# A change to a kernel

A Trainium2 kernel in Tile for eight cores. Each change is traced through the code before it is run; then its result is given, and at the end why.

## The inputs

From the reference program:

~~~python
D_MODEL = 1024
BATCH = 1
SEQ = 512
DEPTH = 1
HEAD_DIM = 64
DIL_GROUPS = ((128, 1), (512, 4), (2048, 16))
A_HEADS_PER_GROUP = 4
A_HEADS = A_HEADS_PER_GROUP * len(DIL_GROUPS)
A_OUT = A_HEADS_PER_GROUP * HEAD_DIM
B_HEADS = 4
B_V_DIM = 2 * HEAD_DIM
B_OUT = B_HEADS * B_V_DIM
C_HEADS = 4
C_OUT = C_HEADS * HEAD_DIM
IDX_HEADS = 8
IDX_DIM = 64
TOPK_MAX = 256
D_FF = 2816
NUM_BUCKETS = 32
MAX_DISTANCE = 2048
BIAS_HEADS = A_HEADS + B_HEADS + C_HEADS
Q_BLOCK = 128
RMS_EPS = 1e-6
A_QKV_COLS = 3 * A_HEADS * HEAD_DIM
B_QK_COLS = 4 * B_HEADS * HEAD_DIM
B_V_COLS = B_HEADS * B_V_DIM
C_COLS = C_HEADS * HEAD_DIM + 2 * HEAD_DIM
IDX_COLS = IDX_HEADS * IDX_DIM + IDX_DIM + IDX_HEADS
GATE_COLS = 3 * D_MODEL
N_IN = A_QKV_COLS + B_QK_COLS + B_V_COLS + C_COLS + IDX_COLS + GATE_COLS
kernel_name = "hybrid_gated_dilated_diff_dsa_macaron"
_drawn_inputs = setup_float32
def setup_float32(seed: int = 0) -> dict:
    key = jax.random.key(0)
    ks = jax.random.split(key, 20)
    f32 = jnp.float32
    def dense(k, shape, fan_in):
        return jax.random.normal(k, shape, f32) * fan_in ** -0.5
    def gain(k, shape):
        return 1.0 + 0.05 * jax.random.normal(k, shape, f32)
    return {
        "x": jax.random.normal(ks[0], (BATCH, SEQ, D_MODEL), f32),
        "rel_bias": 0.5 * jax.random.normal(ks[1], (NUM_BUCKETS, BIAS_HEADS), f32),
        "ffn1_norm": gain(ks[2], (DEPTH, D_MODEL)),
        "ffn1_w_gate": dense(ks[3], (DEPTH, D_MODEL, D_FF), D_MODEL),
        "ffn1_w_up": dense(ks[4], (DEPTH, D_MODEL, D_FF), D_MODEL),
        "ffn1_w_down": dense(ks[5], (DEPTH, D_FF, D_MODEL), D_FF),
        "mix_norm": gain(ks[6], (DEPTH, D_MODEL)),
        "w_in": dense(ks[7], (DEPTH, D_MODEL, N_IN), D_MODEL),
        "qk_gain": gain(ks[8], (DEPTH, 3, 2, HEAD_DIM)),
        "diff_lambda": 0.1 * jax.random.normal(ks[9], (DEPTH, 4, HEAD_DIM), f32),
        "diff_out_norm": gain(ks[10], (DEPTH, B_V_DIM)),
        "w_branch_a": dense(ks[11], (DEPTH, A_OUT, D_MODEL), A_OUT),
        "w_branch_b": dense(ks[12], (DEPTH, B_OUT, D_MODEL), B_OUT),
        "w_branch_c": dense(ks[13], (DEPTH, C_OUT, D_MODEL), C_OUT),
        "w_out": dense(ks[14], (DEPTH, D_MODEL, D_MODEL), D_MODEL),
        "ffn2_norm": gain(ks[15], (DEPTH, D_MODEL)),
        "ffn2_w_gate": dense(ks[16], (DEPTH, D_MODEL, D_FF), D_MODEL),
        "ffn2_w_up": dense(ks[17], (DEPTH, D_MODEL, D_FF), D_MODEL),
        "ffn2_w_down": dense(ks[18], (DEPTH, D_FF, D_MODEL), D_FF),
    }
def setup_float32(seed=0):
    import zlib
    import numpy as np
    out = dict(_drawn_inputs(seed))
    spreads = {}
    factors = {'diff_lambda': 6.548, 'ffn2_norm': 3.155}
    for name, (base, spread) in spreads.items():
        noise = np.random.default_rng([zlib.crc32(name.encode()), seed]).standard_normal(out[name].shape)
        drawn = base * np.exp(spread * noise) if base else spread * noise
        out[name] = __import__('jax').numpy.asarray(drawn.astype(out[name].dtype))
    for name, factor in factors.items():
        out[name] = (out[name] * factor).astype(out[name].dtype)
    return out
def setup_inputs():
    return {k: jnp.asarray(v).astype(jnp.bfloat16) for k, v in setup_float32(0).items()}
~~~

## The kernel

This version passes the check below. Parts that the changes do not touch are left out, as marked.

~~~python
import math
import numpy as np
import ml_dtypes
import concourse.bass as bass
from concourse import mybir
AF = mybir.ActivationFunctionType
ALU = mybir.AluOpType
AX = mybir.AxisListType
BF = mybir.dt.bfloat16
F32 = mybir.dt.float32
CORES = ("core_a", "core_b", "hbm")
GROUP = [list(range(8))]
NEG = -30000.0
BIG = 3.0e38
EPS = 1e-6
# ... lines 16 to 46 left out
    for h2 in range(2):
# ... lines 48 to 61 left out
def kernel(tc, ins, outs):
    nc = tc.nc
    PE, DVE, ACT, POOL, SP = nc.tensor, nc.vector, nc.scalar, nc.gpsimd, nc.sync
    x, out = ins["x"], outs[0]
    def sync_dep(inst, on, why="order"):
        tc.add_manual_dep(
            inst.ins, on.ins.name,
            mybir.DependencyInfo(mybir.DependencyClass.Sync, mybir.DependencyReason.DATA), reason=why)
# ... lines 70 to 74 left out
    with tc.sbuf_pool(name="sb", bufs=1) as sb, tc.psum_pool(name="psum", bufs=6) as pp, \
            tc.manual_schedule(engines={ET.SP, ET.PE, ET.DVE, ET.Activation}):
        def ps(shape, dt=F32, name="ps", tag="ps", bufs=6):
            return pp.tile(shape, dt, name=name, tag=tag, bufs=bufs)
# ... lines 79 to 84 left out
        SP.dma_start(out=idt[:], in_=ctab[:, C_ID:C_ID + 128])
        grow = sb.tile([16, 128], BF, name="grow")
        DVE.memset(grow[:], 0.0)
        SP.dma_start(out=grow[0:8, :], in_=ins["ffn1_norm"][0].rearrange("(k p) -> k p", p=128))
        for t in range(2, 4):
            SP.dma_start(out=xt[:, t, :], in_=x[0, t * 128:(t + 1) * 128, :])
        perm = cst[:, C_PERM:C_PERM + 128]
        ident = idt[:]
        ident2 = cst[:, C_ID2:C_ID2 + 64]
# ... lines 94 to 97 left out
        mhalf = sb.tile([128, 8], F32, name="mhalf")
        DVE.memset(mhalf[:], -0.5)
        warm = sb.tile([128, 1], F32, name="warm")
        silu0 = ACT.activation(warm[:], mhalf[:, 0:1], AF.Silu)
        def load_ffn(n, eng, gate=None):
            wg = sb.tile([128, 8, 352], BF, name="wg" + n, tag="wg")
            wu = sb.tile([128, 8, 352], BF, name="wu" + n, tag="wu")
            wd = sb.tile([128, 3, 1024], BF, name="wd" + n, tag="wd")
            l = []
            for w_, nm in ((wg, "gate"), (wu, "up")):
                v = ins[f"ffn{n}_w_{nm}"][0].rearrange("(k p) f -> p k f", p=128)
                for h in range(2):
                    l.append(eng.dma_start(out=w_[:, 4 * h:4 * h + 4, :], in_=v[:, 4 * h:4 * h + 4, :]))
# ... lines 111 to 116 stand in the diff
        def load_cols(c0, n, name, tag=None):
            t_ = sb.tile([128, 8, n], BF, name=name, tag=tag or name)
            i_ = SP.dma_start(out=t_[:], in_=win[:, c0:c0 + n].rearrange("(k p) f -> p k f", p=128))
            return t_, i_
        SP.dma_start(out=cst[:], in_=ctab[:])
        rb = sb.tile([36, 25], BF, name="rb")
        oh = sb.tile([36, 1024], BF, name="oh", tag="f2k", bufs=4)
        rbl = sb.tile([32, 20], BF, name="rbl")
        SP.dma_start(out=rbl[:], in_=ins["rel_bias"][:, :])
        SP.dma_start(out=oh[:], in_=nc.inline_tensor(_onehot_table(), name="ohtab")[:])
        wI2, _ = load_cols(4096, 712, "wI2")
        gmix = sb.tile([128, 512], BF, name="gmix")
        gf2 = sb.tile([128, 512], BF, name="gf2")
        def view(a, dims):
# ... lines 131 to 138 stand in the diff
        xrow = x[0].rearrange("(a q) f -> a (q f)", q=16)
        for hf in range(2):
            SP.dma_start(out=xo[hf * 64:(hf + 1) * 64, :],
                         in_=view(xrow[bass.ds(pid, 25), hf * 512:(hf + 1) * 512], [[131072, 4], [1024, 16], [1, 512]]))
        dlr = sb.tile([128, 256], BF, name="dlr")
        SP.dma_start(out=dlr[:], in_=ins["diff_lambda"].rearrange("o a e -> o (a e)").to_broadcast([128, 256]))
        grow2 = sb.tile([16, 128], BF, name="grow2")
        DVE.memset(grow2[:], 0.0)
        qg = ins["qk_gain"][0].rearrange("b s e -> (b s) e")
        for h in range(2):
            SP.dma_start(out=grow2[0:6, h * 64:(h + 1) * 64], in_=qg)
        SP.dma_start(out=grow2[6:7, :], in_=ins["diff_out_norm"][:, :])
        xT = sb.tile([128, 8, 512], BF, name="xT", tag="tB")
        g1f = sb.tile([128, 16], F32, name="g1f")
        pg1 = ps([128, 16], BF)
# ... lines 154 to 157 left out
        for th in range(2):
            for kk in range(4):
                pt = ps([128, 2, 2, 128])
                for k in range(2):
                    for t in range(2):
                        c0 = (kk * 2 + k) * 128
                        PE.matmul(pt[:, k, t, :], lhsT=xt[:, 2 * th + t, c0:c0 + 128], rhs=ident, start=True, stop=True)
                for k in range(2):
                    kc = kk * 2 + k
                    o = xT[:, kc, th * 256:(th + 1) * 256]
                    i_ = pt[:, k].rearrange("p t c -> p (t c)")
# ... lines 169 to 173 left out
        for t in (1, 0, 3, 2):
# ... lines 175 to 177 left out
            else:
                DVE.scalar_tensor_tensor(junk[:], xt[:, t, :], 1.0, xt[:, t, :], op0=ALU.mult, op1=ALU.mult,
                                         accum_out=ssx[:, t:t + 1])
# ... lines 181 to 183 left out
        def x_scale():
            for t in range(4):
                dg = sb.tile([128, 128], BF, name="dgx", bufs=2)
# ... lines 187 to 189 left out
        def rs_piece(cc, rc, part, t):
            return cc.remote_dma_broadcast_einops(
                rc[:, t, :], part[:, t, :], remote_sem=cc.sems[t],
                rearrange="R (S q) f -> S (R q) f", sizes=dict(S=8))
        def ffn(rhs, rsb, w, stream, hook=None, table=None):
# ... lines 195 to 205 left out
            def gate(m):
                mm = MS[m][1]
                g_ = sb.tile([128, 512], F32, name="gs", tag="f2k", bufs=4)
# ... lines 209 to 238 left out
            with tc.collective(replica_groups=GROUP, shared_outs=[rc[:]], sems=4, stream=stream) as cc:
                for t in range(4):
# ... lines 241 to 245 left out
                    cc.wait_inc(cc.sems[t], inc, acquire=[rc[:, t, :]])
                trig = cc.last_trigger
            return rc, trig
        def rs_sum(rc, adds, ts=range(4), name="px"):
            px = ps([128, 512], name=name, tag="acc", bufs=2)
            for i, a in enumerate(adds):
                PE.matmul(px[:], lhsT=ident, rhs=a, start=i == 0, stop=False, skip_group_check=True)
            for t in ts:
                for hf in range(2):
                    PE.matmul(px[hf * 64:(hf + 1) * 64, :], lhsT=cst[:, C_SEL + t * 64:C_SEL + (t + 1) * 64],
                              rhs=rc[:, t, hf * 512:(hf + 1) * 512], start=False, stop=t == ts[-1],
                              skip_group_check=True)
            return px
        def split_bf(p_, nm):
            hi_ = sb.tile([128, 512], BF, name=nm + "h")
            lo_ = sb.tile([128, 512], BF, name=nm + "l")
            ACT.copy(hi_[:], p_[:])
            DVE.tensor_tensor(lo_[:], p_[:], hi_[:], op=ALU.subtract)
            return [hi_[:], lo_[:]]
        tbs = sb.tile([25, 1024], BF, name="tbs", tag="f2k", bufs=4)
        bdr = nc.dram_tensor("bias_rev", [25, 1024], BF, kind="Internal")
        bias = sb.tile([128, 12, 512], BF, name="bias", tag="tA")
        mrev = sb.tile([128, 256], BF, name="mrev")
        shift = 112 - 16 * pid
        def build_table():
# ... lines 271 to 273 left out
            DVE.tensor_copy(rv[:, :, 6:10], rbl[:, 12:16].unsqueeze(1).to_broadcast([32, 2, 4]))
            DVE.tensor_copy(rv[:, :, 10:12], rbl[:, 16:20].rearrange("p (h a) -> p h a", h=2))
            for n in range(2):
                pb = ps([25, 512])
# ... lines 278 to 283 stand in the diff
            for t in range(4):
                for h2 in range(2):
# ... lines 286 to 330 stand in the diff
            pr = ps([128, 64])
            PE.matmul(pr[:], lhsT=onesb[0:64, :], rhs=dg[:], start=True, stop=True)
            DVE.tensor_copy(dst, pr[:])
        def warm_pe(n):
# ... lines 335 to 366 stand in the diff
            return allgather(oT_all[:, :, k0 * 64:k1 * 64], oT[:, k0:k1, :].rearrange("p k j -> p (k j)"), stream)
        def proj(parts, name="pj"):
# ... lines 369 to 409 stand in the diff
        wk = sb.tile([128, 256], F32, name="wk", tag="wk")
        lst = sb.tile([128, 132], F32, name="lst")
        tk_state = [0]
        def topk(n):
            for _ in range(n):
                r, second = divmod(tk_state[0], 2)
                if tk_state[0] >= 31:
                    return
                tk_state[0] += 1
                src = s0 if r == 0 else wk
                sl = lst[:, 1 + 8 * r:9 + 8 * r]
                if second:
                    DVE.match_replace(wk[:], sl, src[:], -BIG)
                else:
                    DVE.max(sl, src[:])
# ... lines 425 to 431 stand in the diff
            return L
        def st_exp(L, nm, s_):
            P = sb.tile([128, 512], BF, name="P", tag="P", bufs=7)
            ACT.activation(P[:], L[:], AF.Exp, bias=nm, accum_out=s_)
            return P
        def st_soft(L):
            nm = sb.tile([128, 1], F32, name="nm", bufs=4)
            DVE.tensor_reduce(nm[:], L[:], AX.X, ALU.max, negate=True)
            s_ = sb.tile([128, 1], F32, name="s_", bufs=4)
            return st_exp(L, nm[:], s_[:]), s_
        def st_diag(s_, w, second=None):
            DVE.reciprocal(s_[:], s_[:])
            dg = sb.tile([128, w], BF, name="dg%d" % w, bufs=3)
            DVE.tensor_scalar(dg[:], ident2 if w == 64 else ident, s_[:], second, op0=ALU.mult,
                              **({} if second is None else dict(op1=ALU.mult)))
            return dg
        def st_trans(P, dg, w, eng):
            pt = ps([128, 4, w])
            for t in range(4):
                PE.matmul(pt[:, t, :], lhsT=P[:, t * 128:(t + 1) * 128], rhs=dg[:], start=True, stop=True)
            PT = sb.tile([128, 4, w], BF, name="PT%d" % w, tag="PT", bufs=4)
            (ACT.copy if eng is ACT else DVE.tensor_copy)(PT[:], pt[:])
# ... lines 454 to 460 stand in the diff
            WT = st_trans(P, dg, 64, ACT)
            yield
            hh, i = h // 2, h % 2
# ... lines 464 to 470 stand in the diff
        def unit_c(i):
            L = st_logits(10 + i, qcT[:, i, :], kta(kci_all, 0), extra=madd)
            P, s_ = st_soft(L)
            yield
            dg = st_diag(s_, 128)
            PT = st_trans(P, dg, 128, ACT)
            yield
# ... lines 478 to 484 stand in the diff
        def adv(*gens):
            for g in gens:
                next(g, None)
        DVE.memset(lst[:, 0:1], BIG)
        warm_pe(8)
        pgr = ps([128, 16], BF)
        PE.transpose(pgr[:], grow2[:], ident[0:16, 0:16])
# ... lines 492 to 494 left out
        DVE.scalar_tensor_tensor(gg[:], grv[:, :, 0], 0.125, grv[:, :, 1], op0=ALU.mult, op1=ALU.mult)
        DVE.tensor_scalar(don[:], graw[:, 6:7], 0.8, None, op0=ALU.mult)
        lp = sb.tile([128, 2, 64], F32, name="lp")
        dlv = dlr[:].rearrange("p (a b e) -> p a b e", a=2, b=2)
        DVE.tensor_tensor(lp[:], dlv[:, :, 0, :], dlv[:, :, 1, :], op=ALU.mult)
        ls = sb.tile([128, 2], F32, name="ls")
        DVE.reduce_sum(ls[:], lp[:], axis=AX.X)
        le = sb.tile([128, 2], F32, name="le")
        ACT.activation(le[:], ls[:], AF.Exp)
        DVE.memset(cvec[0:64], 1.0)
# ... lines 505 to 556 stand in the diff
            if i % 2 == 0:
                ACT.activation(rl[:], pr[:], AF.Relu)
# ... lines 559 to 653 stand in the diff
            DVE.tensor_scalar(dg[:], ident, ors[:, i:i + 1], None, op0=ALU.mult)
            PE.matmul(pon[:, i, :], lhsT=obs[:, i, :], rhs=dg[:], start=True, stop=True)
# ... lines 656 to 671 stand in the diff
            nm = sb.tile([128, 1], F32, name="nmA", bufs=2)
            DVE.tensor_reduce(nm[:], mx[:], AX.X, ALU.min)
            return nm
        def a_diag(sm):
            s_ = sb.tile([128, 1], F32, name="sA", bufs=2)
            DVE.reduce_sum(s_[:], sm[:], axis=AX.X)
            return st_diag(s_, 128)
# ... lines 679 to 701 stand in the diff
        L0 = []
        for g in range(3):
            L0.append(a_logit(0, g, mxs[0]))
            topk(1)
# ... lines 706 to 708 left out
        for g in range(3):
            L1.append(a_logit(1, g, mxs[1]))
            topk(1)
        dg0 = a_diag(sms[0])
        pv0 = ps([128, 128], name="pvA", tag="acc", bufs=2)
# ... lines 714 to 734 left out
        pv1a = ps([128, 128], name="pvA", tag="acc", bufs=2)
        PT0 = st_trans(P1[0], dg1, 128, ACT)
        a_put(0, pv0)
        adv(C[0])
        a_av(1, 0, pv1a, PT0)
        PT1 = st_trans(P1[1], dg1, 128, DVE)
        adv(C[1])
        a_av(1, 1, pv1a, PT1)
        PT2 = st_trans(P1[2], dg1, 128, ACT)
        adv(C[0], C[1])
        trig_oc = gather_o(6, 8, "ag8")
# ... lines 746 to 753 stand in the diff
            for kt in kts:
                PE.matmul(pb[:], lhsT=wb[:, kt, :], rhs=hrhs(oT_all, kt), start=kt == kts[0], stop=kt == kts[-1])
            y_ = sb.tile([128, 512], F32, name="y%d" % b, tag="f2k", bufs=4)
            DVE.scalar_tensor_tensor(y_[:], tht[:, b, :], 1.0, pb[:], op0=ALU.add, op1=ALU.mult)
            ys[b] = y_
            if b == 2:
                y12 = sb.tile([128, 512], F32, name="y12", tag="f2k", bufs=4)
                DVE.tensor_tensor(y12[:], ys[1][:], ys[2][:], op=ALU.add)
        yb = sb.tile([128, 512], BF, name="yb", tag="s1k", bufs=3)
        DVE.tensor_tensor(yb[:], y12[:], ys[0][:], op=ALU.add)
        rcm = sb.tile([128, 4, 1024], BF, name="rcm", tag="tc")
        partm = sb.tile([128, 4, 1024], BF, name="partm", tag="tB")
        with tc.collective(replica_groups=GROUP, shared_outs=[rcm[:]], sems=4, stream="rsm") as cc:
            for t in range(4):
                for n in range(2):
                    pd = ps([128, 512])
                    PE.matmul(pd[:], lhsT=yb[:, t * 128:(t + 1) * 128], rhs=wo[:, n * 512:(n + 1) * 512],
                              start=True, stop=True)
                    o = partm[:, t, n * 512:(n + 1) * 512]
                    if n == 0:
                        last_m = ACT.copy(o, pd[:])
                    else:
                        DVE.tensor_copy(o, pd[:])
                inc = rs_piece(cc, rcm, partm, t)
                cc.wait_inc(cc.sems[t], inc, acquire=[rcm[:, t, :]])
        pz = rs_sum(rcm, x1)
# ... lines 780 to 796 stand in the diff
        rsb2 = sb.tile([128, 512], BF, name="rsb2", tag="rsbm")
# ... lines 798 to 805 stand in the diff
            fin = sb.tile([128, 512], BF, name="fin", tag="s1k", bufs=3)
            DVE.tensor_copy(fin[:, 0:256], px2[:, 0:256])
            ACT.copy(fin[:, 256:512], px2[:, 256:512])
            with tc.collective(replica_groups=GROUP, shared_outs=[fina[c * 64 + pc * 32:c * 64 + pc * 32 + 32] for c in range(2)],
                               sems=1, stream="ag11%d" % pc) as cc:
                n_ = 0
                rows = [slice(c * 64 + pc * 32, c * 64 + pc * 32 + 32) for c in range(2)]
                for r_ in rows:
                    n_ += cc.remote_dma_broadcast_einops(fina[r_], fin[r_, :], remote_sem=cc.sems[0],
                                                         repeat="R p f -> S p R f")
                cc.wait_inc(cc.sems[0], n_, acquire=[fina[r_] for r_ in rows])
            for c in range(2):
                for t in (2 * pc, 2 * pc + 1):
                    (SP if t % 2 == 0 else ACT).dma_start(
                        out=ov[c, t], in_=fina[c * 64 + t * 16:c * 64 + t * 16 + 16, :, :])
~~~

## The check

Each version is built for the chip and then run in the instruction-level simulator with its race detector on. The run must end, and the outputs must be finite and agree with the reference within bounds. A version can fail by a data race, a semaphore race, a deadlock, NaN or inf, wrong values, a read of memory that it has not written, or a refusal by the build. The simulator fills memory that was never written with NaN and refuses most reads of bytes that still belong to an earlier tile. Tile gives a tile its slot at its first write; tiles of one tag take their slots in the order in which the code first writes them, while other ready work may be reordered; a deadlock over slots is found when the kernel is built.

## Change 1, to the kernel above

~~~diff
--- before.py
+++ after.py
@@ -111,6 +111,8 @@
             d = ins[f"ffn{n}_w_down"][0]
             l.append(eng.dma_start(out=wd[:, 0:2, :], in_=d[0:256, :].rearrange("(m p) f -> p m f", p=128)))
             l.append(eng.dma_start(out=wd[:96, 2, :], in_=d[256:352, :]))
+            if gate is not None:
+                sync_dep(l[0], gate)
             return wg, wu, wd, l
         f1 = load_ffn("1", SP)
         win = ins["w_in"][0]
@@ -131,8 +133,6 @@
             return bass.AP(tensor=a.tensor, offset=a.offset, ap=dims)
         def load_gain(tl, nm):
             SP.dma_start(out=tl[:], in_=view(ins[nm][0:1, :], [[512, 2], [0, 64], [1, 512]]))
-        wBk, l_bk = load_cols(2816, 512, "wBk", "W4")
-        wBv, _ = load_cols(3328, 512, "wBv", "W5")
         load_gain(gmix, "mix_norm")
         pid = nc.sync.partition_id()
         xo = sb.tile([128, 512], BF, name="xo")
@@ -278,6 +278,8 @@
                 PE.matmul(pb[:], lhsT=rb[:], rhs=oh[:, n * 512:(n + 1) * 512], start=True, stop=True)
                 (ACT.copy if n == 0 else DVE.tensor_copy)(tbs[:, n * 512:(n + 1) * 512], pb[:])
             SP.dma_start(out=bdr[:], in_=tbs[:])
+            for c0, n, d0 in ((0, 128, 0), (768, 128, 128), (2304, 64, 256), (2816, 64, 320)):
+                load_own(Wqk, c0, n, d0)
             for h2 in range(2):
                 a = bdr[24:25, bass.ds(shift + h2 * 256, 384 + 15 + 256)]
                 SP.dma_start(out=mrev[h2 * 64:(h2 + 1) * 64, :], in_=view(a, [[128, 4], [1, 16], [1, 256]]))
@@ -286,45 +288,51 @@
                     a = bdr[h2 * 12:h2 * 12 + 12, bass.ds(shift + 128 * t, 15 + 512)]
                     SP.dma_start(out=bias[h2 * 64 + t * 16:h2 * 64 + t * 16 + 16, :, :],
                                  in_=view(a, [[1, 16], [1024, 12], [1, 512]]))
+        Wqk = sb.tile([128, 8, 384], BF, name="Wqk")
+        Wv = sb.tile([128, 8, 192], BF, name="Wv")
+        colB = (pid % 2) * 256 + (pid // 2) * 64
+        def load_own(w_, c0, n, d0):
+            o_ = c0 + (pid * 128 if n == 128 else pid * 64 if c0 == 3328 else colB)
+            return SP.dma_start(out=w_[:, :, d0:d0 + n],
+                                in_=win[:, bass.ds(o_, n)].rearrange("(k p) f -> p k f", p=128))
         rc1, trig1 = ffn(lambda k: xT[:, k, :], rsb1[:], f1, "rs1", hook=x_scale, table=build_table)
-        wAk = sb.tile([128, 8, 768], BF, name="wAk", tag="W2")
-        wAv = sb.tile([128, 8, 768], BF, name="wAv", tag="W3")
-        wAq = sb.tile([128, 8, 768], BF, name="wAq", tag="W1")
-        def load_half(w_, c0, h, on=None):
-            i_ = SP.dma_start(out=w_[:, 4 * h:4 * h + 4, :], in_=win[h * 512:(h + 1) * 512, c0:c0 + 768].rearrange(
-                "(k p) f -> p k f", p=128))
-            if on is not None:
-                sync_dep(i_, on)
-        wBq, ld = load_cols(2304, 512, "wBq", "W6")
+        ld = load_own(Wv, 1536, 128, 0)
         sync_dep(ld, trig1)
-        load_half(wAk, 768, 0)
+        load_own(Wv, 3328, 64, 128)
         wIq, _ = load_cols(3840, 256, "wIq")
-        load_half(wAk, 768, 1)
         halves = sb.tile([128, 128], F32, name="halves")
         DVE.tensor_scalar(halves[:, 0:64], ident2, 1.0 / 1024, None, op0=ALU.mult)
         DVE.tensor_scalar(halves[:, 64:128], ident2, 1.0 / 1024, None, op0=ALU.mult)
-        def raw_T(xf, g, hT, *engs):
+        epsm = sb.tile([128, 128], F32, name="epsm")
+        DVE.memset(epsm[:], EPS * 512)
+        FK = (0, 1, 4, 5, 2, 3, 6, 7)
+        def raw_T(xf, g, hT, engs, rs=None):
             xg = sb.tile([128, 512], BF, name="nxg", tag="s1k", bufs=3)
             DVE.tensor_tensor(xg[:], xf[:], g[:], op=ALU.mult)
-            hv = hT.rearrange("p (h i) j -> p i h j", h=2)
+            rhs = ident
+            if rs is not None:
+                rs = rs()
+                dg = sb.tile([128, 128], BF, name="dgn")
+                DVE.tensor_scalar(dg[:], ident, rs[:], None, op0=ALU.mult)
+                rhs = dg[:]
             for s in range(2):
+                hv = hT[:, 4 * s:4 * s + 4].rearrange("p (h i) j -> p i h j", h=2)
                 pt = ps([128, 2, 128])
                 for i in range(2):
-                    PE.matmul(pt[:, i, :], lhsT=xg[:, (2 * s + i) * 128:(2 * s + i + 1) * 128], rhs=ident,
+                    PE.matmul(pt[:, i, :], lhsT=xg[:, (2 * s + i) * 128:(2 * s + i + 1) * 128], rhs=rhs,
                               start=True, stop=True)
-                (ACT.copy if engs[s % len(engs)] is ACT else DVE.tensor_copy)(
-                    hv[:, 2 * s:2 * s + 2], pt[:].rearrange("p i (h j) -> p i h j", h=2))
+                (ACT.copy if engs[s] is ACT else DVE.tensor_copy)(
+                    hv, pt[:].rearrange("p i (h j) -> p i h j", h=2))
         def stats(xf):
             sq = sb.tile([128, 512], BF, name="nsq", tag="s1k", bufs=3)
             ss = sb.tile([128, 1], F32, name="nss", bufs=2)
             ACT.activation(sq[:], xf[:], AF.Square, accum_out=ss[:])
             pm = ps([128, 1])
-            PE.matmul(pm[:], lhsT=halves[:], rhs=ss[:], start=True, stop=True)
-            ms = sb.tile([128, 1], F32, name="nms", bufs=2)
-            DVE.tensor_scalar(ms[:], pm[:], EPS, None, op0=ALU.add)
+            PE.matmul(pm[:], lhsT=epsm[:], rhs=halves[:, 0:1], start=True, stop=False)
+            PE.matmul(pm[:], lhsT=halves[:], rhs=ss[:], start=False, stop=True)
             rs = sb.tile([128, 1], F32, name="nrs", bufs=2)
-            POOL.tensor_tensor(rs[:], ms[:], mhalf[:, 0:1], op=ALU.pow)
-            return ms, rs
+            POOL.tensor_tensor(rs[:], pm[:], mhalf[:, 0:1], op=ALU.pow)
+            return rs
         def rs_row(rs, dst):
             dg = sb.tile([64, 64], BF, name="rdg", bufs=2)
             DVE.tensor_scalar(dg[:], ident2[0:64], rs[0:64], None, op0=ALU.mult)
@@ -335,32 +343,38 @@
             pw_ = ps([128, 512])
             for _ in range(n):
                 PE.matmul(pw_[:], lhsT=ident, rhs=cst[:, 0:512], start=True, stop=True)
-        kB = sb.tile([128, 4, 64], BF, name="kB")
-        kA = sb.tile([128, 6, 64], BF, name="kA")
         kci = sb.tile([64, 128], BF, name="kci")
-        vB = sb.tile([128, 320], BF, name="vB")
-        vA = sb.tile([128, 384], BF, name="vA")
-        POOL.memset(vB[64:128, 256:320], 0.0)
-        kB_all = sb.tile([128, 8, 256], BF, name="kB_all")
-        kA_all = sb.tile([128, 8, 384], BF, name="kA_all")
         kci_all = sb.tile([64, 8, 128], BF, name="kci_all")
-        vB_all = sb.tile([128, 8, 320], BF, name="vB_all")
-        vA_all = sb.tile([128, 8, 384], BF, name="vA_all")
-        hT_all = sb.tile([128, 8, 9 * 64], BF, name="hT_all", tag="tc")
+        vC = sb.tile([64, 64], BF, name="vC")
+        vC_all = sb.tile([128, 4, 64], BF, name="vC_all")
+        kA = sb.tile([128, 4, 128], BF, name="kA")
+        kB = sb.tile([64, 4, 128], BF, name="kB")
+        qA = sb.tile([128, 8, 128], BF, name="qA")
+        qB = sb.tile([64, 8, 64], BF, name="qB")
+        vA = sb.tile([128, 4, 128], BF, name="vA")
+        vB = sb.tile([128, 4, 64], BF, name="vB")
+        POOL.memset(qA[:], 0.0)
+        kA_all = sb.tile([128, 8, 512], BF, name="kA_all")
+        kB_all = sb.tile([64, 8, 512], BF, name="kB_all")
+        qA_all = sb.tile([128, 8, 128], BF, name="qA_all")
+        qB_all = sb.tile([64, 8, 64], BF, name="qB_all")
+        vA_all = sb.tile([128, 8, 512], BF, name="vA_all")
+        vB_all = sb.tile([128, 8, 256], BF, name="vB_all")
+        hT_all = [sb.tile([128, 8, 256], BF, name="hT_all%d" % i) for i in range(2)]
         oT_all = sb.tile([128, 8, 8 * 64], BF, name="oT_all", tag="tB")
         oT = sb.tile([128, 8, 64], BF, name="oT")
-        bdA = sb.tile([128, 6, 128], BF, name="bdA")
-        bdB = sb.tile([128, 4, 128], BF, name="bdB")
-        POOL.memset(bdA[:], 0.0)
-        POOL.memset(bdB[:], 0.0)
         gg = sb.tile([128, 3], F32, name="gg")
         don = sb.tile([128, 1], F32, name="don")
         cvec = sb.tile([128, 1], F32, name="cvec")
-        hT = sb.tile([128, 9, 64], BF, name="hT")
-        meps = sb.tile([128, 1], F32, name="meps")
+        hT = sb.tile([128, 8, 64], BF, name="hT")
         def allgather(dst, src, stream, pattern="R p f -> S p R f", **kw):
             with tc.collective(replica_groups=GROUP, shared_outs=[dst], sems=1, stream=stream) as cc:
                 n_ = cc.remote_dma_broadcast_einops(dst, src, remote_sem=cc.sems[0], repeat=pattern, **kw)
+                cc.wait_inc(cc.sems[0], n_, acquire=[dst])
+                return cc.last_trigger
+        def alltoall(dst, src, stream):
+            with tc.collective(replica_groups=GROUP, shared_outs=[dst], sems=1, stream=stream) as cc:
+                n_ = cc.remote_dma_broadcast_einops(dst, src, remote_sem=cc.sems[0], rearrange="R p S f -> S p R f")
                 cc.wait_inc(cc.sems[0], n_, acquire=[dst])
                 return cc.last_trigger
         def gather_o(k0, k1, stream):
@@ -369,41 +383,25 @@
             p_ = ps([128, 512], name=name)
             for k in range(8):
                 for hf, c0, rhs, n in parts:
-                    PE.matmul(p_[hf * 64:(hf + 1) * 64, c0:c0 + n], lhsT=hT[:, k, :], rhs=rhs(k),
+                    PE.matmul(p_[hf * 64:(hf + 1) * 64, c0:c0 + n], lhsT=hT[:, k, :], rhs=rhs(FK[k]),
                               start=k == 0, stop=k == 7)
             return p_
-        def mhe(w, h0):
-            return lambda k: w[:, k, :].rearrange("p (m h e) -> p h m e", m=2, e=64)[:, h0:h0 + 2]
         def qk_sq(pv, nh, pr=slice(0, 128)):
             sq = sb.tile([128, 6, 64], F32, name="qsq", tag="f2k", bufs=4)
-            ACT.activation(sq[pr, :nh], pv, AF.Square)
+            ACT.activation(sq[pr, :nh], pv, AF.Square, scale=0.125)
             return sq
         def qk_rs(sq, nh, pr=slice(0, 128)):
-            ss = sb.tile([128, 6], F32, name="qss", bufs=3)
+            ss = sb.tile([128, 6], F32, name="qss", bufs=4)
             DVE.reduce_sum(ss[pr, :nh], sq[pr, :nh], axis=AX.X)
-            ms = sb.tile([128, 6], F32, name="qms", bufs=3)
-            DVE.tensor_scalar(ms[pr, :nh], ss[pr, :nh], 1.0 / 64, meps[pr], op0=ALU.mult, op1=ALU.add)
-            rs = sb.tile([128, 6], F32, name="qrs", bufs=3)
-            POOL.tensor_tensor(rs[pr, :nh], ms[pr, :nh], mhalf[pr, :nh], op=ALU.pow)
+            rs = sb.tile([128, 6], F32, name="qrs", bufs=4)
+            POOL.tensor_scalar(ss[pr, :nh], ss[pr, :nh], EPS, None, op0=ALU.add)
+            POOL.tensor_tensor(rs[pr, :nh], ss[pr, :nh], mhalf[pr, :nh], op=ALU.pow)
             return rs
         def qk_mul(dst, pv, rs, nh, pr=slice(0, 128)):
             DVE.tensor_tensor(dst, pv, rs[pr, :nh].unsqueeze(2).to_broadcast([pr.stop - pr.start, nh, 64]),
                               op=ALU.mult)
         def hd(p_, nh, pr=slice(0, 128)):
             return p_[pr, 0:nh * 64].rearrange("p (h e) -> p h e", e=64)
-        def tr_heads(kn, n):
-            pt = ps([128, n, 128], BF)
-            for i in range(n):
-                PE.transpose(pt[:, i, :], kn[:, 2 * i:2 * i + 2, :].rearrange("p h e -> p (h e)"), ident)
-            return pt
-        def put_k(dst, pt):
-            ACT.copy(dst.rearrange("p (f i) j -> p i f j", f=2), pt[:].rearrange("p i (f j) -> p i f j", f=2))
-        def put_q(bd, pt, gi):
-            bv = bd.rearrange("p (f i) c -> p i f c", f=2)
-            ptv = pt[:].rearrange("p i (f j) -> p i f j", f=2)
-            for h in range(2):
-                r = slice(h * 64, (h + 1) * 64)
-                ACT.activation(bv[r, :, :, h * 64:(h + 1) * 64], ptv[r], AF.Copy, scale=gg[r, gi:gi + 1])
         def kta(al, a):
             return al[:, :, a * 64:(a + 1) * 64].rearrange("p R (t q) -> p t R q", t=4)
         s0 = sb.tile([128, 256], F32, name="s0", tag="s0")
@@ -425,7 +423,12 @@
         def st_logits(bias_i, lhs, rhs, extra=None):
             L = ps([128, 512])
             PE.matmul(L[:], lhsT=perm, rhs=bias[:, bias_i, :], start=True, stop=False, skip_group_check=True)
-            PE.matmul(L[:], lhsT=lhs, rhs=rhs, start=False, stop=extra is None, skip_group_check=True)
+            if isinstance(lhs, list):
+                for m in range(2):
+                    PE.matmul(L[m * 64:(m + 1) * 64, :], lhsT=lhs[m], rhs=rhs[m], start=False, stop=m == 1,
+                              skip_group_check=True)
+            else:
+                PE.matmul(L[:], lhsT=lhs, rhs=rhs, start=False, stop=extra is None, skip_group_check=True)
             if extra is not None:
                 PE.matmul(L[:, 0:256], lhsT=E0, rhs=extra[:], start=False, stop=False, skip_group_check=True)
                 PE.matmul(L[:, 256:512], lhsT=E1, rhs=extra[:], start=False, stop=True, skip_group_check=True)
@@ -454,7 +457,8 @@
             return PT
         ob = sb.tile([128, 2, 128], F32, name="ob")
         def unit_b(h):
-            L = st_logits(6 + h, bdB[:, h, :], kta(kB_all, h))
+            L = st_logits(6 + h, [qB_all[:, 2 * h + m, :] for m in range(2)],
+                          [kB_all[:, 2 * h + m, :] for m in range(2)])
             P, s_ = st_soft(L)
             yield
             dg = st_diag(s_, 64, cvec[:])
@@ -464,7 +468,7 @@
             r = slice(hh * 64, (hh + 1) * 64)
             po = ps([128, 128])
             for t in range(4):
-                PE.matmul(po[r, :], lhsT=WT[:, t, :], rhs=vB_all[:, hh * 4 + t, i * 128:(i + 1) * 128],
+                PE.matmul(po[r, :], lhsT=WT[:, t, :], rhs=vB_all[:, 2 * h:2 * h + 2, t * 64:(t + 1) * 64],
                           start=t == 0, stop=t == 3)
             ACT.copy(ob[r, i, :], po[r, :])
         oc_box = []
@@ -478,7 +482,7 @@
             if i == 0:
                 oc_box.append(ps([128, 128], name="oc", tag="acc", bufs=2))
             for t in range(4):
-                PE.matmul(oc_box[0][i * 64:(i + 1) * 64, :], lhsT=vB_all[:, t, 256:320], rhs=PT[:, t, :],
+                PE.matmul(oc_box[0][i * 64:(i + 1) * 64, :], lhsT=vC_all[:, t, :], rhs=PT[:, t, :],
                           start=t == 0, stop=t == 3)
             if i == 1:
                 DVE.tensor_copy(oT[:, 6:8, :].rearrange("p h j -> p (h j)"), oc_box[0][:])
@@ -505,52 +509,78 @@
         DVE.scalar_tensor_tensor(cvec[64:128], le[64:128, 1:2], -0.2, le[64:128, 0:1],
                                  op0=ALU.add, op1=ALU.subtract)
         px = rs_sum(rc1, [xo[:]])
-        raw_T(px, gmix, hT[:, 0:8], DVE)
-        ms1, rs1 = stats(px)
-        POOL.tensor_scalar(meps[:], ms1[:], EPS, None, op0=ALU.mult)
+        raw_T(px, gmix, hT[:], (DVE, ACT), rs=lambda: stats(px))
+        with tc.collective(replica_groups=GROUP, shared_outs=[h_[:] for h_ in hT_all], sems=2, stream="ag6") as cc:
+            for s in range(2):
+                n_ = cc.remote_dma_broadcast_einops(
+                    hT_all[s][:], hT[:, 4 * s:4 * s + 4, :].rearrange("p k j -> p (k j)"),
+                    remote_sem=cc.sems[s], repeat="R p f -> S p R f")
+                cc.wait_inc(cc.sems[s], n_, acquire=[hT_all[s][:]])
         lo, hi = slice(0, 64), slice(64, 128)
         p2 = ps([128, 512])
         for k in range(8):
-            PE.matmul(p2[0:64, 0:128], lhsT=hT[:, k, :], rhs=wI2[:, k, 0:128], start=k == 0, stop=k == 7)
-            PE.matmul(p2[64:128, 0:72], lhsT=hT[:, k, :], rhs=wI2[:, k, 640:712], start=k == 0, stop=k == 7)
+            PE.matmul(p2[0:64, 0:128], lhsT=hT[:, k, :], rhs=wI2[:, FK[k], 0:128], start=k == 0, stop=k == 7)
+            PE.matmul(p2[64:128, 0:72], lhsT=hT[:, k, :], rhs=wI2[:, FK[k], 640:712], start=k == 0, stop=k == 7)
         for k in range(8):
-            PE.matmul(p2[0:64, 128:136], lhsT=hT[:, k, :], rhs=wI2[:, k, 704:712], start=k == 0, stop=k == 7)
+            PE.matmul(p2[0:64, 128:136], lhsT=hT[:, k, :], rhs=wI2[:, FK[k], 704:712], start=k == 0, stop=k == 7)
         ckn = sb.tile([128, 64], BF, name="ckn")
         sq2 = qk_sq(hd(p2, 1, lo), 1, lo)
-        ACT.activation(ckn[64:128, :], p2[64:128, 0:64], AF.Copy, scale=rs1[64:128])
+        ACT.copy(ckn[64:128, :], p2[64:128, 0:64])
         rck = qk_rs(sq2, 1, lo)
         wix = sb.tile([128, 4], F32, name="wix")
         DVE.tensor_copy(wix[0:64, :], p2[0:64, 128:132])
         DVE.tensor_copy(wix[64:128, :], p2[64:128, 68:72])
+        qk_mul(ckn[0:64].rearrange("p (o e) -> p o e", o=1), hd(p2, 1, lo), rck, 1, lo)
         Dw = sb.tile([128, 4, 64], BF, name="Dw")
-        DVE.tensor_tensor(Dw[:], ident2.unsqueeze(1).to_broadcast([128, 4, 64]),
-                          wix[:].unsqueeze(2).to_broadcast([128, 4, 64]), op=ALU.mult)
-        qk_mul(ckn[0:64].rearrange("p (o e) -> p o e", o=1), hd(p2, 1, lo), rck, 1, lo)
         p1 = proj([(0, 0, lambda k: wI2[:, k, 128:384], 256), (1, 0, lambda k: wI2[:, k, 384:640], 256)])
-        pk2 = proj([(0, 0, mhe(wBk, 0), 256), (1, 0, mhe(wBk, 2), 256)])
-        ACT.activation(vB[0:64, 256:320], p2[0:64, 64:128], AF.Copy, scale=rs1[0:64])
-        qi = sb.tile([128, 256], BF, name="qi")
-        ACT.activation(qi[:], p1[:, 0:256], AF.Copy, scale=rs1[:])
+        ACT.copy(vC[:], p2[0:64, 64:128])
         pk = ps([64, 128], BF)
         PE.transpose(pk[:], ckn[:], ident)
         DVE.tensor_copy(kci[:], pk[:])
         trig_1 = allgather(kci_all[:], kci[:], "ag1")
-        sqk = qk_sq(hd(pk2, 4), 4)
-        rkb = qk_rs(sqk, 4)
-        pv2 = proj([(0, 0, lambda k: wBv[:, k, 0:256], 256), (1, 0, lambda k: wBv[:, k, 256:512], 256)])
+        allgather(vC_all[:], vC[:], "ag3", "R (a q) f -> S (R q) a f", sizes=dict(a=4))
+        qi = sb.tile([128, 256], BF, name="qi")
+        ACT.copy(qi[:], p1[:, 0:256])
+        DVE.tensor_tensor(Dw[:], ident2.unsqueeze(1).to_broadcast([128, 4, 64]),
+                          wix[:].unsqueeze(2).to_broadcast([128, 4, 64]), op=ALU.mult)
+        wG = sb.tile([128, 3, 8, 128], BF, name="wG")
+        for b in range(3):
+            l_ = SP.dma_start(out=wG[:, b], in_=win[:, bass.ds(4808 + b * 1024 + pid * 128, 128)].rearrange(
+                "(k p) f -> p k f", p=128))
+            if b == 0:
+                sync_dep(l_, trig_1)
+        wb = sb.tile([128, 8, 128], BF, name="wb")
+        for k0, k1, nm_ in ((0, 2, "a"), (2, 6, "b"), (6, 8, "c")):
+            SP.dma_start(out=wb[:, k0:k1, :], in_=ins["w_branch_" + nm_][0].rearrange("(k p) f -> p k f", p=128))
+        wo = sb.tile([128, 1024], BF, name="wo")
+        SP.dma_start(out=wo[:], in_=ins["w_out"][0])
+        load_gain(gf2, "ffn2_norm")
+        pq3 = proj([(0, 0, lambda k: wIq[:, k, 0:128], 128), (1, 0, lambda k: wIq[:, k, 128:256], 128)])
+        x1 = split_bf(px, "x1")
         pq = ps([64, 4, 128], BF)
         for i in range(4):
             PE.transpose(pq[:, i, :], qi[:, i * 64:(i + 1) * 64], ident)
         qiT = sb.tile([64, 4, 128], BF, name="qiT")
         ACT.copy(qiT[:], pq[:])
-        ACT.activation(vB[:, 0:256], pv2[:, 0:256], AF.Copy, scale=rs1[:])
-        kn2 = sb.tile([128, 4, 64], BF, name="kn2")
-        qk_mul(kn2[:], hd(pk2, 4), rkb, 4)
-        pq2 = proj([(0, 0, mhe(wBq, 0), 256), (1, 0, mhe(wBq, 2), 256)])
-        sqb = qk_sq(hd(pq2, 4), 4)
-        rqb = qk_rs(sqb, 4)
+        sqc = qk_sq(hd(pq3, 2), 2)
+        rqc = qk_rs(sqc, 2)
+        qn3 = sb.tile([128, 2, 64], BF, name="qn3")
+        qk_mul(qn3[:], hd(pq3, 2), rqc, 2)
+        def hw(k, t):
+            return hT_all[k // 4][:, :, (k % 4) * 64 + t * 16:(k % 4) * 64 + t * 16 + 16]
+        pqk = [ps([128, 512], name="pqk", **(dict(tag="acc", bufs=2) if t < 2 else {})) for t in range(4)]
+        def qk_cols(t, s):
+            for k in range(4 * s, 4 * s + 4):
+                PE.matmul(pqk[t][:, 0:384], lhsT=hw(k, t), rhs=Wqk[:, FK[k], :], start=k == 0, stop=k == 7)
+        for t in range(4):
+            qk_cols(t, 0)
+        pt3 = ps([64, 2, 128], BF)
+        for i in range(2):
+            PE.transpose(pt3[:, i, :], qn3[:, i, :], ident)
+        qcT = sb.tile([64, 2, 128], BF, name="qcT")
+        ACT.activation(qcT[:], pt3[:], AF.Copy, scale=gg[0:64, 2:3])
         rls = []
-        def idx_relu(i):
+        for i in range(4):
             pr = ps([128, 512])
             PE.matmul(pr[:], lhsT=qiT[:, i, :], rhs=kta(kci_all, 1), start=True, stop=True)
             rl = sb.tile([128, 512], BF, name="rl", tag="P", bufs=7)
@@ -559,95 +589,115 @@
             else:
                 DVE.tensor_scalar(rl[:], pr[:], 0.0, None, op0=ALU.max)
             rls.append(rl)
-        put_k(kB[:], tr_heads(kn2, 2))
-        trig_2 = allgather(kB_all[:], kB[:].rearrange("p a j -> p (a j)"), "ag2")
-        trig_vb = allgather(vB_all[:], vB[:], "ag3", "R (a q) f -> S (R q) a f", sizes=dict(a=8))
-        x1 = split_bf(px, "x1")
-        load_half(wAv, 1536, 0, trig_2)
-        load_half(wAv, 1536, 1, trig_vb)
-        load_half(wAq, 0, 0)
-        load_half(wAq, 0, 1)
-        for i in range(4):
-            idx_relu(i)
-        qn2 = sb.tile([128, 4, 64], BF, name="qn2")
-        qk_mul(qn2[:], hd(pq2, 4), rqb, 4)
-        rs_row(rs1, hT[:, 8, :])
+        qk_cols(0, 1)
+        qk_cols(1, 1)
+        sq0 = qk_sq(hd(pqk[0], 6), 6)
+        sq1 = qk_sq(hd(pqk[1], 6), 6)
         sc = ps([128, 256])
         PE.matmul(sc[:], lhsT=perm, rhs=mrev[:], start=True, stop=False, skip_group_check=True)
         for i in range(4):
             for hf in range(2):
                 PE.matmul(sc[hf * 64:(hf + 1) * 64, :], lhsT=Dw[:, i, :], rhs=rls[i][:, hf * 256:(hf + 1) * 256],
                           start=False, stop=i == 3, skip_group_check=True)
+        qk_cols(2, 1)
+        qk_cols(3, 1)
+        rs_0 = qk_rs(sq0, 6)
+        rs_1 = qk_rs(sq1, 6)
         DVE.tensor_copy(s0[:], sc[:])
-        put_q(bdB[:], tr_heads(qn2, 2), 1)
-        topk(1)
-        pk1 = proj([(0, 0, lambda k: wAk[:, k, 0:384], 384), (1, 0, lambda k: wAk[:, k, 384:768], 384)])
-        sqa = qk_sq(hd(pk1, 6), 6)
+        sq2_ = qk_sq(hd(pqk[2], 6), 6)
+        sq3_ = qk_sq(hd(pqk[3], 6), 6)
+        kn = [sb.tile([128, 6, 64], BF, name="kn%d" % t) for t in range(4)]
+        topk(1)
+        qk_mul(kn[0][:], hd(pqk[0], 6), rs_0, 6)
+        rs_2 = qk_rs(sq2_, 6)
+        topk(1)
+        qk_mul(kn[1][:], hd(pqk[1], 6), rs_1, 6)
+        rs_3 = qk_rs(sq3_, 6)
+        def v_cols(tp):
+            pv = ps([128, 2, 192], name="pv")
+            for i in range(2):
+                for k in range(8):
+                    PE.matmul(pv[:, i, :], lhsT=hw(k, 2 * tp + i), rhs=Wv[:, FK[k], :], start=k == 0, stop=k == 7)
+            return pv
+        def qk_out(tp):
+            pt = ps([128, 4, 2, 128], BF, name="pqkT")
+            for i in range(2):
+                kf = kn[2 * tp + i][:].rearrange("p h e -> p (h e)")
+                PE.transpose(pt[0:64, 2, i, :], kf[:, 256:320], ident)
+                PE.transpose(pt[0:64, 3, i, :], kf[:, 320:384], ident)
+            for i in range(2):
+                kf = kn[2 * tp + i][:].rearrange("p h e -> p (h e)")
+                PE.transpose(pt[:, 0, i, :], kf[:, 0:128], ident)
+                PE.transpose(pt[:, 1, i, :], kf[:, 128:256], ident)
+            def qdst(q_, r, h):
+                return q_[r, :, h * 64 + 32 * tp:h * 64 + 32 * tp + 32].rearrange("p R (t q) -> p t R q", t=2)
+            def qsrc(r, c):
+                return pt[r, c].rearrange("p t (R q) -> p t R q", q=16)
+            ACT.copy(kB[:, 2 * tp:2 * tp + 2, :], pt[0:64, 3])
+            ACT.activation(qdst(qB, slice(0, 64), 0), qsrc(slice(0, 64), 2), AF.Copy, scale=gg[0:64, 1:2])
+            ACT.copy(kA[:, 2 * tp:2 * tp + 2, :], pt[:, 1])
+            for h in range(2):
+                r = slice(h * 64, (h + 1) * 64)
+                ACT.activation(qdst(qA, r, h), qsrc(r, 0), AF.Copy, scale=gg[r, 0:1])
+        qk_out(0)
+        pva = v_cols(0)
+        topk(1)
+        qk_mul(kn[2][:], hd(pqk[2], 6), rs_2, 6)
+        topk(1)
+        qk_mul(kn[3][:], hd(pqk[3], 6), rs_3, 6)
+        qk_out(1)
+        allgather(kB_all[:], kB[:].rearrange("p t j -> p (t j)"), "ag2")
+        alltoall(qB_all[:], qB[:], "aq2")
+        topk(1)
+        pvb = v_cols(1)
+        DVE.tensor_copy(vB[:, 0:2, :], pva[:, :, 128:192])
+        topk(1)
+        DVE.tensor_copy(vB[:, 2:4, :], pvb[:, :, 128:192])
+        allgather(vB_all[:], vB[:].rearrange("p t j -> p (t j)"), "ag7v")
+        allgather(kA_all[:], kA[:].rearrange("p t j -> p (t j)"), "ag4")
+        alltoall(qA_all[:], qA[:], "aq4")
+        ACT.copy(vA[:, 0:2, :], pva[:, :, 0:128])
+        ACT.copy(vA[:, 2:4, :], pvb[:, :, 0:128])
+        trig_av = allgather(vA_all[:], vA[:].rearrange("p t j -> p (t j)"), "ag5")
+        f2 = load_ffn("2", SP, gate=trig_av)
+        def hrhs(al, k):
+            return al[:, :, k * 64:(k + 1) * 64].rearrange("p R (t q) -> p t R q", t=4)
+        tht = sb.tile([128, 3, 512], BF, name="tht", tag="act")
+        for b in (1, 2, 0):
+            pg = ps([128, 512])
+            for k in range(8):
+                PE.matmul(pg[:], lhsT=wG[:, b, FK[k], :], rhs=hrhs(hT_all[k // 4], k % 4), start=k == 0, stop=k == 7)
+            ACT.activation(tht[:, b, :], pg[:], AF.Tanh, scale=0.5)
+            topk(1)
         topk(2)
         B = [unit_b(h) for h in range(4)]
         adv(B[0])
         topk(1)
-        rka = qk_rs(sqa, 6)
         adv(B[1])
         topk(1)
-        pq3 = proj([(0, 0, lambda k: wIq[:, k, 0:128], 128), (1, 0, lambda k: wIq[:, k, 128:256], 128)])
-        sqc = qk_sq(hd(pq3, 2), 2)
         adv(B[0])
         topk(1)
-        kn1 = sb.tile([128, 6, 64], BF, name="kn1")
-        qk_mul(kn1[:], hd(pk1, 6), rka, 6)
-        rqc = qk_rs(sqc, 2)
         adv(B[2])
         topk(1)
-        adv(B[0])
-        put_k(kA[:], tr_heads(kn1, 3))
-        trig_ak = allgather(kA_all[:], kA[:].rearrange("p a j -> p (a j)"), "ag4")
-        trig_h = allgather(hT_all[:], hT[:].rearrange("p k j -> p (k j)"), "ag6")
-        adv(B[1])
+        adv(B[1], B[0])
         topk(1)
         adv(B[3])
         topk(1)
-        adv(B[2])
-        adv(B[1])
-        topk(1)
-        qn3 = sb.tile([128, 2, 64], BF, name="qn3")
-        qk_mul(qn3[:], hd(pq3, 2), rqc, 2)
+        adv(B[2], B[1])
+        topk(1)
+        adv(B[3], B[2])
+        topk(1)
         adv(B[3])
-        adv(B[2])
-        topk(1)
-        pv1 = proj([(0, 0, lambda k: wAv[:, k, 0:384], 384), (1, 0, lambda k: wAv[:, k, 384:768], 384)])
-        ACT.activation(vA[:], pv1[:, 0:384], AF.Copy, scale=rs1[:])
-        trig_av = allgather(vA_all[:], vA[:], "ag5", "R (a q) f -> S (R q) a f", sizes=dict(a=8))
-        adv(B[3])
-        topk(1)
-        wG = sb.tile([128, 3, 8, 128], BF, name="wG", tag="W4")
-        for b in range(3):
-            SP.dma_start(out=wG[:, b], in_=win[:, bass.ds(4808 + b * 1024 + pid * 128, 128)].rearrange(
-                "(k p) f -> p k f", p=128))
-        wb = sb.tile([128, 8, 128], BF, name="wb", tag="W5")
-        for k0, k1, nm_ in ((0, 2, "a"), (2, 6, "b"), (6, 8, "c")):
-            SP.dma_start(out=wb[:, k0:k1, :], in_=ins["w_branch_" + nm_][0].rearrange("(k p) f -> p k f", p=128))
-        wo = sb.tile([128, 1024], BF, name="wo", tag="W6")
-        SP.dma_start(out=wo[:], in_=ins["w_out"][0])
-        load_gain(gf2, "ffn2_norm")
         oss = sb.tile([128, 2], F32, name="oss")
         osq = sb.tile([128, 128], BF, name="osq")
         for i in range(2):
-            ACT.activation(osq[:], ob[:, i, :], AF.Square, accum_out=oss[:, i:i + 1])
+            ACT.activation(osq[:], ob[:, i, :], AF.Square, scale=128 ** -0.5, accum_out=oss[:, i:i + 1])
         obs = sb.tile([128, 2, 128], BF, name="obs")
         ACT.copy(obs[:], ob[:])
-        POOL.tensor_scalar(oss[:], oss[:], 1.0 / 128, EPS, op0=ALU.mult, op1=ALU.add)
         ors = sb.tile([128, 2], F32, name="ors")
+        POOL.tensor_scalar(oss[:], oss[:], EPS, None, op0=ALU.add)
         POOL.tensor_tensor(ors[:], oss[:], mhalf[:, 0:2], op=ALU.pow)
         topk(2)
-        pq1 = proj([(0, 0, lambda k: wAq[:, k, 0:384], 384), (1, 0, lambda k: wAq[:, k, 384:768], 384)])
-        sqq = qk_sq(hd(pq1, 6), 6)
-        pt3 = ps([64, 2, 128], BF)
-        for i in range(2):
-            PE.transpose(pt3[:, i, :], qn3[:, i, :], ident)
-        qcT = sb.tile([64, 2, 128], BF, name="qcT")
-        ACT.activation(qcT[:], pt3[:], AF.Copy, scale=gg[0:64, 2:3])
-        topk(1)
         pon = ps([128, 2, 128])
         for i in range(2):
             dg = sb.tile([128, 128], BF, name="dg128", bufs=3)
@@ -656,16 +706,9 @@
         ACT.activation(oT[:, 2:6, :].rearrange("p (f i) j -> p i f j", f=2),
                        pon[:].rearrange("p i (f j) -> p i f j", f=2), AF.Copy, scale=don[:])
         trig_ob = gather_o(2, 6, "ag7")
-        topk(1)
-        rqa = qk_rs(sqq, 6)
-        topk(3)
-        qn1 = sb.tile([128, 6, 64], BF, name="qn1")
-        qk_mul(qn1[:], hd(pq1, 6), rqa, 6)
-        put_q(bdA[:], tr_heads(qn1, 3), 0)
-        f2 = load_ffn("2", SP)
         def a_logit(p_, g, mx):
             a = 2 * g + p_
-            L = st_logits(a, bdA[:, a, :], kta(kA_all, a))
+            L = st_logits(a, qA_all[:, a, :], kA_all[:, a, :])
             DVE.tensor_reduce(mx[:, g:g + 1], L[:], AX.X, ALU.max, negate=True)
             return L
         def a_max(mx):
@@ -679,23 +722,11 @@
         def a_av(p_, g, pv, PT):
             a = 2 * g + p_
             for t in range(4):
-                PE.matmul(pv[:], lhsT=vA_all[:, (a // 3) * 4 + t, (a % 3) * 128:(a % 3 + 1) * 128],
+                PE.matmul(pv[:], lhsT=vA_all[:, a, t * 128:(t + 1) * 128],
                           rhs=PT[:, t, :], start=(g == 0 and t == 0), stop=(g == 2 and t == 3))
         def a_put(p_, pv):
             ACT.copy(oT[0:64, p_, :], pv[0:64, 0:64])
             ACT.copy(oT[64:128, p_, :], pv[64:128, 64:128])
-        def hrhs(al, k):
-            return al[:, :, k * 64:(k + 1) * 64].rearrange("p R (t q) -> p t R q", t=4)
-        tht = sb.tile([128, 3, 512], BF, name="tht", tag="act")
-        rsbm = sb.tile([128, 512], BF, name="rsbm", tag="rsbm")
-        POOL.tensor_copy(rsbm[:].rearrange("p (t R q) -> p t R q", t=4, R=8), hrhs(hT_all, 8))
-        def gate_b(b):
-            pg = ps([128, 512])
-            for k in range(8):
-                PE.matmul(pg[:], lhsT=wG[:, b, k, :], rhs=hrhs(hT_all, k), start=k == 0, stop=k == 7)
-            gs = sb.tile([128, 512], F32, name="gts", tag="f2k", bufs=4)
-            DVE.tensor_tensor(gs[:], pg[:], rsbm[:], op=ALU.mult)
-            ACT.activation(tht[:, b, :], gs[:], AF.Tanh, scale=0.5)
         mxs = [sb.tile([128, 3], F32, name="mxA", bufs=2) for _ in range(2)]
         sms = [sb.tile([128, 3], F32, name="smA", bufs=2) for _ in range(2)]
         topk(2)
@@ -746,8 +777,6 @@
         a_av(1, 2, pv1a, PT2)
         a_put(1, pv1a)
         trig_oa = gather_o(0, 2, "ag9")
-        for b in (1, 2, 0):
-            gate_b(b)
         ys = {}
         for b, kts in ((1, range(2, 6)), (2, range(6, 8)), (0, range(0, 2))):
             pb = ps([128, 512])
@@ -780,17 +809,15 @@
         silu1 = ACT.activation(warm[:], mhalf[:, 0:1], AF.Silu)
         order(silu1, last_m)
         h2 = sb.tile([128, 8, 64], BF, name="h2", tag="wk")
-        raw_T(pz, gf2, h2[:], DVE)
+        raw_T(pz, gf2, h2[:], (DVE, ACT))
         h2a = sb.tile([128, 8, 512], BF, name="h2a", tag="tA")
         h2s = sb.tile([128, 8, 64], BF, name="h2s", tag="s0")
         h2r = sb.tile([128, 64], BF, name="h2r")
-        hv = h2a[:].rearrange("p R (h i j) -> p R h i j", h=2, j=64)
-        sv = h2[:].rearrange("p (h i) j -> p h i j", h=2)
         with tc.collective(replica_groups=GROUP, shared_outs=[h2a[:], h2s[:]], sems=2, stream="ag10") as cc:
             n_ = cc.remote_dma_broadcast_einops(h2a[:], h2[:].rearrange("p k j -> p (k j)"),
                                                 remote_sem=cc.sems[0], repeat="R p f -> S p R f")
             cc.wait_inc(cc.sems[0], n_, acquire=[h2a[:]])
-            _, rs2 = stats(pz)
+            rs2 = stats(pz)
             rs_row(rs2, h2r[:])
             n_ = cc.remote_dma_broadcast_einops(h2s[:], h2r[:], remote_sem=cc.sems[1], repeat="R p f -> S p R f")
             cc.wait_inc(cc.sems[1], n_, acquire=[h2s[:]])
@@ -798,8 +825,8 @@
         POOL.tensor_copy(rsb2[:].rearrange("p (t R q) -> p t R q", t=4, R=8),
                          h2s[:].rearrange("p R (t q) -> p t R q", t=4))
         x2 = split_bf(pz, "x2")
-        rc2, _ = ffn(lambda k: hrhs(h2a, k), rsb2[:], f2, "rs2")
-        fina = sb.tile([128, 8, 512], BF, name="fina", tag="W2")
+        rc2, _ = ffn(lambda k: hrhs(h2a, FK.index(k)), rsb2[:], f2, "rs2")
+        fina = sb.tile([128, 8, 512], BF, name="fina")
         ov = out[0].rearrange("(t R q) (c f) -> c t q R f", t=4, R=8, c=2)
         for pc in range(2):
             px2 = rs_sum(rc2, x2, ts=(2 * pc, 2 * pc + 1))
~~~

### Trace

**Step 1. The hunks in order.**
- `load_ffn`: a `sync_dep` from the first load to `gate`.
- `wBk`, `wBv` loads removed (tags W4, W5).
- `build_table`: four `load_own` calls into `Wqk`.
- `Wqk`, `Wv`, `colB`, `load_own` added; the wA and wBq loads removed.
- `epsm`, `FK`, `raw_T`, `stats` rewritten: the PSUM tile `pm`, and POOL.
- Gathered tiles renamed and reshaped (`kA_all`, `qA_all`, `vA_all`, `vC_all`, `hT_all` as a list); `alltoall` added.
- `proj` indexes through `FK`; `qk_sq` and `qk_rs` fold the mean into a scale.
- `st_logits` takes a list; `unit_b`, `unit_c`, `a_logit`, `a_av` read the new layouts.
- Main body: projections per core on `hT_all`, `pqk` on tags `acc` and `ps`, `qk_out`, seven or so exchanges, gates moved earlier.
- FFN2: `raw_T` with two engines, `rs2 = stats(pz)`, `FK.index(k)`, `fina` with its own slot.

**Step 2. Names in `load_own`.** Is `Wqk` bound when `build_table` calls `load_own(Wqk, c0, n, d0)`? The function is only defined there; it is passed as `table=build_table` to `ffn`, which stands after `Wqk = sb.tile(...)` and `def load_own`. Both are bound by then. Offsets: c0=0, n=128 gives pid·128, at most 896..1024; c0=768 gives at most 1664..1792; c0=2304 gives 2304+colB, where pid 7 has 256+192=448, ending at 2816. `Wv` at 1536+896+128=2560 is inside `win`. Cores 6 and 7 load columns of another section for branch A, but `a = 2 * g + p_` reaches only 5, so those heads are not used. No access is out of bounds.

**Step 3. The feature order `FK`.** `raw_T` writes chunk 2s+i, for half h, to `hT[:, 4 * s + 2 * h + i]`. The feature chunk is 4h+2s+i. First trip s=0: slots 0,1,2,3 hold 0,1,4,5. Last trip s=1: slots 4..7 hold 2,3,6,7. That is exactly `FK = (0, 1, 4, 5, 2, 3, 6, 7)`. In `ffn`, `FK.index(k)` finds the slot of chunk k. The indexing agrees.

**Step 4. The value of `pm`.** Does `epsm` give EPS? `halves[:, 0:1]` is `ident2` column 0 over 1024, nonzero at partitions 0 and 64. The product is 2·(EPS·512)/1024 = EPS. The second matmul adds the mean with `start=False, stop=True` onto the same column, whose bits the first matmul set. The arithmetic is right, and both operands are F32 in SBUF.

**Step 5. Who reads `pm`.** The old lines were `DVE.tensor_scalar(ms[:], pm[:], EPS, ...)` followed by `POOL.tensor_tensor(rs[:], ms[:], ...)`, so POOL saw the SBUF tile `ms`. The new line is

`POOL.tensor_tensor(rs[:], pm[:], mhalf[:, 0:1], op=ALU.pow)`

What memory is `pm` in? `pm = ps([128, 1])`, and `ps` returns `pp.tile(...)` with `pp` from `tc.psum_pool(name="psum", bufs=6)`. So `pm` is PSUM. `POOL` is `nc.gpsimd` by the unpacking at the head of `kernel`. The operand is therefore a PSUM source on GpSimd.

The Trainium skill's PSUM page states that GpSimd has no PSUM read or write port and that any GpSimd operation with a PSUM operand fails the back end's verifier. The engine is named explicitly as `nc.gpsimd`, so no automatic engine choice can move it to DVE. The call does occur: `rs=lambda: stats(px)` is run by `rs = rs()` in `raw_T` because `rs is not None`, and `rs2 = stats(pz)` runs it again. This is not data-dependent; the instruction is illegal on every schedule.

**Step 6. Other POOL operations.** `POOL.tensor_scalar(ss[pr, :nh], ...)` and the pow in `qk_rs` use `ss`, `rs`, `mhalf`, all `sb.tile`. `POOL.memset(qA[:], 0.0)` is SBUF. The `oss` operations are SBUF. `rsb2` is copied from `h2s`, SBUF. Only the line in `stats` has a PSUM operand.

**Step 7. Branch A layouts.** By its indices `hw(k, t)` names 128 columns ordered (R, q), which is the natural order of the tokens of `t`. `qk_out(0)` writes t=0,1 into `kA[:, 0:2, :]`; `qk_out(1)` writes t=2,3. `qdst` puts query (t, R, q) at row block R, column h·64+32tp+16t+q, and `alltoall` with `R p S f -> S p R f` hands each destination its own 64 rows. The zeros of `qA` outside the diagonal blocks come from the memset. `kA_all[:, a, :]` is 512 keys in natural order, matching `vA_all[:, a, t * 128:(t + 1) * 128]`.

**Step 8. Branch B and C layouts.** `colB` gives core R=2h+m column m·256+h·64, which is the old `(m h e)` order; `unit_b` reads index `2 * h + m`. `vB_all[:, 2 * h:2 * h + 2, t * 64:(t + 1) * 64]` yields 2·64=128 value columns, as core R holds V columns 64R. `vC_all` has partitions (R, q) and index t from `a=4`, the key order of `kta(kci_all, 0)`. Each match was counted on its indices.

**Step 9. PSUM slots.** `pt` in `qk_out` is 4·2·128·2 = 2048 bytes, one bank. On `acc` with two slots, `px` is read last by `split_bf(px, "x1")` before `pqk[1]` needs its slot, so that slot frees. `pqk[2]` and `pqk[3]` hold two of six `ps` slots; the four `pr` tiles, `pt3`, `sc`, `pva` and the transposes pass through the remaining four, each with a reader issued soon after. No slot cycle shows in the printed lines.

**Step 10. Space.** Six weight tags of 8 to 12 KiB per partition disappear (60 KiB of tiles), while `Wqk`, `Wv`, `wG`, `wb`, `wo`, `fina` add about 27 KiB, and the gathered tiles grow by far less than the difference. Capacity is not a concern.

**Step 11. Weighing.** The index and slot questions close. The certain fault is the PSUM operand on GpSimd in `stats`, met when the kernel is built, before any simulated value, race or wait can matter. The forecast is that the build refuses this version for `pm[:]` as an input of `POOL.tensor_tensor`.

Verdict before the run: the build refuses it (chance of passing: 4 in 100).

### Result

The version was refused by the build.

~~~text
ValueError: I-479 (InstTensorTensor): ins[0], tensor 'ps_475', is in PSUM, which the Pool engine (nc.gpsimd) cannot read or write, and the compiler refuses it. Issue this instruction on nc.vector or nc.scalar, or give it a tensor in SBUF
~~~

## Why change 1 failed

Another version passed the same check. Against the failing version (the hunks that bear on the fault; 9 others are left out):

~~~diff
--- before.py
+++ after.py
@@ -303,8 +303,6 @@
         halves = sb.tile([128, 128], F32, name="halves")
         DVE.tensor_scalar(halves[:, 0:64], ident2, 1.0 / 1024, None, op0=ALU.mult)
         DVE.tensor_scalar(halves[:, 64:128], ident2, 1.0 / 1024, None, op0=ALU.mult)
-        epsm = sb.tile([128, 128], F32, name="epsm")
-        DVE.memset(epsm[:], EPS * 512)
         FK = (0, 1, 4, 5, 2, 3, 6, 7)
         def raw_T(xf, g, hT, engs, rs=None):
             xg = sb.tile([128, 512], BF, name="nxg", tag="s1k", bufs=3)
@@ -328,10 +326,11 @@
             ss = sb.tile([128, 1], F32, name="nss", bufs=2)
             ACT.activation(sq[:], xf[:], AF.Square, accum_out=ss[:])
             pm = ps([128, 1])
-            PE.matmul(pm[:], lhsT=epsm[:], rhs=halves[:, 0:1], start=True, stop=False)
-            PE.matmul(pm[:], lhsT=halves[:], rhs=ss[:], start=False, stop=True)
+            PE.matmul(pm[:], lhsT=halves[:], rhs=ss[:], start=True, stop=True)
             rs = sb.tile([128, 1], F32, name="nrs", bufs=2)
-            POOL.tensor_tensor(rs[:], pm[:], mhalf[:, 0:1], op=ALU.pow)
+            ms = sb.tile([128, 1], F32, name="nms", bufs=2)
+            DVE.tensor_scalar(ms[:], pm[:], EPS, None, op0=ALU.add)
+            POOL.tensor_tensor(rs[:], ms[:], mhalf[:, 0:1], op=ALU.pow)
             return rs
         def rs_row(rs, dst):
             dg = sb.tile([64, 64], BF, name="rdg", bufs=2)
~~~

The message names an `InstTensorTensor` on Pool whose `ins[0]` is a PSUM tensor called `ps_475`. In `stats` the change wrote `POOL.tensor_tensor(rs[:], pm[:], mhalf[:, 0:1], op=ALU.pow)`. Here `POOL` is `nc.gpsimd`, and `pm = ps([128, 1])` comes from `tc.psum_pool` under the default name `ps`. No other printed POOL line has a PSUM operand, so this is the instruction; that the first call, `rs=lambda: stats(px)`, raised it is likely.

The rule is in the message, and the Trainium skill's PSUM page states it too: GpSimd cannot read or write PSUM.

In the kernel before the change, `DVE.tensor_scalar(ms[:], pm[:], EPS, None, op0=ALU.add)` read the PSUM tile and put the sum in `ms`, an SBUF tile, and POOL raised that to the power. The change moved EPS into a second matmul with `epsm`, removed `ms`, and so removed the copy out of PSUM with it.

The repair brings `ms` and the DVE add back and drops `epsm` with its matmul. POOL then has only SBUF operands, which cures the fault. The 9 other hunks are not printed here, and the message names no line outside this one.

On a chip. The build refuses this version, so no program exists and nothing reaches a chip.

The trace in hindsight. Step 5 decided it, by the right cause: `pm` lies in PSUM and POOL is named explicitly.

Two statements do not hold on recount. Step 1 says "seven or so exchanges"; the rewritten main body has nine before `gather_o`: ag6, ag1, ag3, ag2, aq2, ag7v, ag4, aq4, ag5. Step 10 says the gathered tiles grow "by far less than the difference"; the `_all` tiles, leaving out the unchanged `kci_all` and `oT_all` and the old `hT_all` that shared tag `tc`, go from 21504 to 40448 bytes per partition, a growth of 18.5 KiB against 33 KiB, so less but not far less.

Step 4 rests on the left-out `C_ID2` table, step 9 partly on left-out `ffn` lines. The result settles the PSUM question; the refused version's layouts, slots and values are not run.

To carry over. When a change folds an add into a matmul and removes the vector instruction that read the PSUM result, check which engine reads that PSUM tile next; an explicit `nc.gpsimd` instruction may not.
